# A change to a kernel

A Trainium2 kernel in Tile. Each change is traced through the code before it is run; then its result is given, and at the end why.

## The inputs

From the reference program:

~~~python
D_MODEL = 1024
BATCH = 1
SEQ = 1024
DEPTH = 1
DEC_BATCH = 1
DEC_SEQ = 2048
PAST_LEN = 128
GRID_W = 64
NA_HEADS = 8
NA_HEAD_DIM = 64
NA_WIDTH = NA_HEADS * NA_HEAD_DIM
WIN_R = 8
WIN_C = 16
Q_BLOCK_C = 16
K_BLOCK_C = 32
DN_HEADS = 4
DN_HEAD_DIM = 128
DN_WIDTH = DN_HEADS * DN_HEAD_DIM
CONV_K = 5
CHUNK = 64
N_DIR = 2
EPS = 1e-6
PROJ_SIZES = (3 * NA_WIDTH, NA_WIDTH, 3 * DN_WIDTH, DN_WIDTH, N_DIR * DN_HEADS, N_DIR * DN_HEADS, D_MODEL, D_MODEL)
D_IN = 3 * NA_WIDTH + NA_WIDTH + 3 * DN_WIDTH + DN_WIDTH + 2 * N_DIR * DN_HEADS + 2 * D_MODEL
kernel_name = "hybrid_natten_gdn_encoder"
_drawn_inputs = setup_inputs
def setup_inputs(seed: int = 0) -> dict:
    key = jax.random.key(seed)
    ks = jax.random.split(key, 14)
    nrm = jax.random.normal
    x_prompt = nrm(ks[0], (BATCH, SEQ, D_MODEL), jnp.float32)
    x_sample = nrm(ks[1], (DEC_BATCH, DEC_SEQ, D_MODEL), jnp.float32)
    norm_g = 1.0 + 0.02 * nrm(ks[2], (DEPTH, D_MODEL), jnp.float32)
    w_in = nrm(ks[3], (DEPTH, D_MODEL, D_IN), jnp.float32) * D_MODEL ** -0.5
    attn_q_norm_g = 1.0 + 0.02 * nrm(ks[4], (DEPTH, NA_HEAD_DIM), jnp.float32)
    attn_k_norm_g = 1.0 + 0.02 * nrm(ks[5], (DEPTH, NA_HEAD_DIM), jnp.float32)
    attn_rpb = 0.02 * nrm(ks[6], (DEPTH, NA_HEADS, 2 * WIN_R - 1, 2 * WIN_C - 1), jnp.float32)
    dn_conv_w = nrm(ks[7], (DEPTH, CONV_K, 3 * DN_WIDTH), jnp.float32) * CONV_K ** -0.5
    dn_a_log = jnp.log(jax.random.uniform(ks[8], (DEPTH, N_DIR, DN_HEADS), jnp.float32, minval=1.0, maxval=16.0))
    dt = jnp.exp(jax.random.uniform(ks[9], (DEPTH, N_DIR, DN_HEADS), jnp.float32,
                                    minval=math.log(1e-3), maxval=math.log(1e-1)))
    dn_dt_bias = dt + jnp.log(-jnp.expm1(-dt))
    dn_norm_g = 1.0 + 0.02 * nrm(ks[10], (DEPTH, DN_HEAD_DIM), jnp.float32)
    w_branch_a = nrm(ks[11], (DEPTH, NA_WIDTH, D_MODEL), jnp.float32) * NA_WIDTH ** -0.5
    w_branch_b = nrm(ks[12], (DEPTH, DN_WIDTH, D_MODEL), jnp.float32) * DN_WIDTH ** -0.5
    w_out = nrm(ks[13], (DEPTH, D_MODEL, D_MODEL), jnp.float32) * D_MODEL ** -0.5
    return {"x_prompt": x_prompt, "x_sample": x_sample, "norm_g": norm_g, "w_in": w_in,
            "attn_q_norm_g": attn_q_norm_g, "attn_k_norm_g": attn_k_norm_g, "attn_rpb": attn_rpb,
            "dn_conv_w": dn_conv_w, "dn_a_log": dn_a_log, "dn_dt_bias": dn_dt_bias, "dn_norm_g": dn_norm_g,
            "w_branch_a": w_branch_a, "w_branch_b": w_branch_b, "w_out": w_out}
def setup_inputs(seed=0):
    import zlib
    import numpy as np
    out = dict(_drawn_inputs(seed))
    spreads = {}
    factors = {'norm_g': 5.43,
     'attn_q_norm_g': 8.0,
     'attn_k_norm_g': 8.0,
     'attn_rpb': 112.337,
     'dn_norm_g': 23.926}
    for name, (base, spread) in spreads.items():
        noise = np.random.default_rng([zlib.crc32(name.encode()), seed]).standard_normal(out[name].shape)
        drawn = base * np.exp(spread * noise) if base else spread * noise
        out[name] = __import__('jax').numpy.asarray(drawn.astype(out[name].dtype))
    for name, factor in factors.items():
        out[name] = (out[name] * factor).astype(out[name].dtype)
    return out
~~~

## The kernel

This version passes the check below. Parts that the changes do not touch are left out, as marked.

~~~python
from contextlib import ExitStack
import numpy as np
import concourse.bass as bass
import concourse.tile as tile
from concourse import bass_isa, mybir
F32 = mybir.dt.float32
F16 = mybir.dt.float16
BF16 = mybir.dt.bfloat16
I32 = mybir.dt.int32
AF = mybir.ActivationFunctionType
ALU = mybir.AluOpType
AX = mybir.AxisListType
PSUM = bass.MemoryType.PSUM
# ... lines 14 to 34 left out
def emit(nc, tc, x_prompt, x_sample, norm_g, w_in, attn_q_norm_g, attn_k_norm_g, attn_rpb, dn_conv_w, dn_a_log,
         dn_dt_bias, dn_norm_g, w_branch_a, w_branch_b, w_out, cst, y_prompt, y_sample):
    class Pinned:
        def __init__(self, eng, on=False):
# ... lines 39 to 55 left out
                                          mybir.DependencyInfo(mybir.DependencyClass.NoSync, mybir.DependencyReason.DATA),
                                          reason="order")
                    self.last = i
                return i
            return call
    V, S, G, T, SY = (Pinned(e) for e in (nc.vector, nc.scalar, nc.gpsimd, nc.tensor, nc.sync))
    win = w_in[0]
    def pool(name, bufs=1, side=None, space=None):
        kw = {}
        if space is not None:
            kw["space"] = space
        if side is not None:
            kw["side"] = side
        p = tc.tile_pool(name=name, bufs=bufs, **kw)
        return p, p.__enter__()
    def close(p):
        p.__exit__(None, None, None)
    p_dr, dr = pool("dr", space=DRAM)
    p_cp, cp = pool("cp")
    ident = cp.tile([128, 128], F32, name="ident")
    SY.dma_start(ident, cst[:, 0:128])
    pg = cp.tile([128, 1], F32, name="pg")
    def pow2(m, p, s, k, V=V):
        V.tensor_scalar_max(m, m, 1e-30)
        V.tensor_scalar(p.bitcast(I32), m.bitcast(I32), 0x7F800000, None, op0=ALU.bitwise_and)
        V.tensor_scalar(s.bitcast(I32), p.bitcast(I32), -1.0, float((254 + k) << 23), op0=MUL, op1=ADD)
    def rpow(out, in_, halves, n):
        G.tensor_tensor(out, in_, halves[:, 0:1].to_broadcast([128, n]), op=ALU.pow)
    mhalf = cp.tile([128, 1], F32, name="mhalf")
    G.memset(mhalf, -0.5)
    def allmax(sm, m2, m, ps):
        n = m.shape[1]
        for a in range(0, n, ps[2]):
            c = min(ps[2], n - a)
            pm = ps[0].tile([128, ps[2], 128], F32, name="pm", tag=ps[1])
            for i in range(c):
                T.transpose(pm[:, i], m[:, a + i:a + i + 1].to_broadcast([128, 128]), ident)
            V.tensor_reduce(m2[:, a:a + c], pm[:, 0:c], axis=AX.X, op=MAX)
    def amax(m, t):
        V.tensor_reduce(m, t.rearrange("p k c -> p (k c)"), axis=AX.X, op=MAX, apply_absolute_value=True)
    def whl(hi, lo, st, s):
        S.activation(hi, st, AF.Identity, scale=s)
        V.scalar_tensor_tensor(lo, in0=st, scalar=s, in1=hi, op0=MUL, op1=SUB)
    def gemm(ps, whi, wlo, hh, hl, kt=8, c0=0, c1=128, t0=0, t1=512):
        for k in range(kt):
            T.matmul(ps, whi[:, k, c0:c1], hh[:, k, t0:t1], start=(k == 0), stop=False)
            T.matmul(ps, whi[:, k, c0:c1], hl[:, k, t0:t1], start=False, stop=False)
            T.matmul(ps, wlo[:, k, c0:c1], hh[:, k, t0:t1], start=False, stop=(k == kt - 1))
    HB = BLK // 2
    hdr = [dr.tile([128, 2, 2, 8, HB], F16, name=f"hdr{b}") for b in range(NB)]
    obd = [dr.tile([512, BLK], F32, name=f"obd{b}") for b in range(NB)]
    zad = [dr.tile([512, BLK], F32, name=f"zad{b}") for b in range(NB)]
    szd = [dr.tile([512, BLK], F32, name=f"szd{b}") for b in range(NB)]
    gtd = [dr.tile([16, 128, HB], F32, name=f"gtd{i}") for i in range(2 * NB)]
    blk_src = [x_sample[0, BLK * b:BLK * b + BLK, :] for b in range(4)] + \
              [x_prompt[0, BLK * b:BLK * b + BLK, :] for b in range(2)]
    stk = []
    def opn(*a, **k):
        q, t = pool(*a, **k)
        stk.append(q)
        return t
    abp = cp.tile([128, 8], F32, name="abp")
    pab, po_, sab, so_ = (abp[:, i:i + 1] for i in range(4))
    so4 = abp[:, 7:8]
    wt0 = dr.tile([128, 6 * 1024], F16, name="wt0")
    ud = dr.tile([48, 120, 32], F32, name="ud")
    wod = dr.tile([7, 128, 2, 4, 512], F16, name="wod")
    gg, pq, npq = (cp.tile([128, 1], F32, name=n) for n in ("gg", "pq", "npq"))
    zf = cp.tile([128, 8], F32, name="zf")
    def deltanet():
        SLOTS, UNITS, MOST, FIRST, LAST = 7, 33.5, 3000, (0, 4), (3, 5)
        sm = opn("sm", bufs=4)
        dcp = opn("dcp")
        wdp = opn("wdp", bufs=8)
        slot = opn("slot", bufs=SLOTS)
        wk = opn("wk", bufs=2)
        ps_tr = opn("ps_tr", bufs=2, space=PSUM)
        ps_sc = opn("ps_sc", bufs=3, space=PSUM)
        ps_lv = opn("ps_lv", bufs=1, space=PSUM)
        ps_mm = opn("ps_mm", bufs=2, space=PSUM)
# ... lines 136 to 149 stand in the diff
            for c in cs:
                for x in list(gens[c]):
                    if x[0] <= sn and (most is None or max(V.cost, S.cost) < most):
                        r = next(x[1], "end")
                        if r == "end":
                            gens[c].remove(x)
                        else:
                            x[0] = sn + (r or 1)
        def fill(u):
            while T.cost < u:
                if not next(filler, 0):
                    return
        def step_slot():
            nonlocal sn
            T.cost = V.cost = S.cost = 0.0
            for f, a in later.pop(sn, ()):
                f(*a)
            launch()
            advance("S")
            fill(0.25 * UNITS)
            advance("I")
            fill(0.5 * UNITS)
# ... lines 172 to 180 stand in the diff
            advance("F")
            fill(UNITS)
            sn += 1
        class Tile:
            def __init__(self, kind, i, c, h=0):
                self.kind, self.i, self.c, self.h, self.left, self.w, self.w_, self.half = kind, i, c, h, 12, None, None, 0
        GT = [(GA, GB)[i % 2] + 128 * (i // 2) for i in range(16)]
        gtile = iter([Tile("g", i, c) for i, c in enumerate(GT)])
        OFF = (0, 0, 0, 0, 3, 5, 7, 9)
        streams = [[Tile("r", i, c + 128 * h, h) for h in range(4)] for i, c in ((1, KB), (0, QB), (2, VB))]
        streams += [[Tile("z", i, c + 128 * h, h) for h in range(4)] for i, c in enumerate((ZB, ZA))]
        streams += [[next(gtile) for _ in range(4)] for _ in range(3)]
        for s in streams[:4]:
            s.append(next(gtile))
        tiles = [t for p in range(5) for s in streams for t in s[p:p + 1]]
        NT = len(tiles)
        for n, t in enumerate(tiles):
            t.n = n
        wsc, wfc = (dcp.tile([128, NT + 5], F32, name=n) for n in ("wsc", "wfc"))
        wm2 = dcp.tile([128, NT + 20, 2], F32, name="wm2")
        WD = 1
        c1 = dcp.tile([128, 8], F32, name="c1")
        gs, fba, dng, gm, dngz = c1[:, 0:1], c1[:, 1:2], c1[:, 2:3], c1[:, 3:4], c1[:, 4:8]
        grow = slot.tile([128, D], F32, name="grow", tag="KQ")
# ... lines 205 to 211 stand in the diff
        cw = dcp.tile([128, 60], F32, name="cw")
        nal = dcp.tile([128, 8], F32, name="nal")
        dtb = dcp.tile([128, 8], F32, name="dtb")
        def small():
            cwr = wk.tile([60, 128], F32, name="cwr", tag="gr", bufs=1)
            SY.dma_start(cwr, dn_conv_w[0].rearrange("t (g p) -> (t g) p", p=128))
            SY.dma_start(mask_, cst[:, 128:384])
            SY.dma_start(dng, dn_norm_g[0].rearrange("(p o) -> p o", o=1))
            SY.dma_start(nal, dn_a_log.rearrange("o d h -> o (d h)").to_broadcast([128, 8]))
            SY.dma_start(dtb, dn_dt_bias.rearrange("o d h -> o (d h)").to_broadcast([128, 8]))
            yield
            V.tensor_copy(mask.rearrange("p a b -> p (a b)"), mask_)
            cw_ps = ps_tr.tile([128, 512], F32, name="cw_ps", tag="tr")
            T.transpose(cw_ps[:, :60], cwr, ident[:60, :60])
            V.tensor_scalar_mul(cw, cw_ps[:, :60], 2.0)
            S.activation(nal, nal, AF.Exp)
            V.tensor_scalar_mul(nal, nal, -1.0)
        halves, rel = {}, {}
        def load_x(g):
            xt = slot.tile([128, D], F32, name="xt", tag="IT")
            SY.dma_start(xt, blk_src[g // 4][128 * (g % 4):128 * (g % 4) + 128, :])
            return xt
        def rms(xt):
            jk = slot.tile([128, D], BF16, name="jk", tag="Vt")
            ss = sm.tile([128, 2], F32, name="ss")
            ss, rs = ss[:, 0:1], ss[:, 1:2]
            S.activation(jk, xt, AF.Square, accum_out=ss)
            G.tensor_scalar(ss, ss, 1.0 / D, EPS, op0=MUL, op1=ADD)
            G.tensor_tensor(rs, ss, mhalf, op=ALU.pow)
            G.tensor_scalar(rs, rs, gs, 512.0, op0=MUL, op1=MUL)
            return rs
        def normalise(xt, rs):
            V.scalar_tensor_tensor(xt, in0=xt, scalar=rs, in1=grow, op0=MUL, op1=MUL)
        def transposed(xt, hh, t0):
            pts = []
            for half in range(2):
                pt = ps_sc.tile([128, 4, 128], F32, name="pt", tag="sc")
                for j in range(4):
                    k = 4 * half + j
                    T.transpose(pt[:, j, :], xt[:, 128 * k:128 * k + 128], ident)
                pts.append(pt)
                S.activation(hh[:, 4 * half:4 * half + 4, t0:t0 + 128], pt, AF.Copy)
            return pts
        def low_part(pts, hh, hl, t0):
            for half, pt in enumerate(pts):
                ks = slice(4 * half, 4 * half + 4)
                V.tensor_tensor(hl[:, ks, t0:t0 + 128], pt, hh[:, ks, t0:t0 + 128], op=SUB)
        def half_tiles():
            return tuple(hp.tile([128, 8, HB], F16, name=n) for n in ("hh", "hl"))
        ahead = []
        def rows():
            def group(g):
                if x2:
                    xt, rs = x2.pop(0)
                else:
                    xt = load_x(g)
                    yield 2
                    rs = rms(xt)
                    yield
                normalise(xt, rs)
                yield
                ahead.append((g, xt))
            for g in range(2, 24):
                while len(gens["H"]) + len(ahead) + len(live) > 4:
                    yield
                go("H", group(g))
                if g > 3:
                    yield
        def rows_h():
            for n in range(1, 12):
                while n > 1 and rel.get(n - 2, sn) >= sn:
                    yield
                t = half_tiles()
                b, j = divmod(n, 2)
                for i in range(2):
                    while not ahead:
                        yield
                    g, xt = ahead.pop(0)
                    pts = transposed(xt, t[0], 128 * i)
                    end(low_part, pts, *t, 128 * i)
# ... lines 292 to 297 left out
        def factors(a, b, ts):
# ... lines 299 to 304 left out
            for c in range(0, n, 4):
                pm = ps_tr.tile([128, 4, 128], F32, name="pm", tag="tr")
                for i in range(c, min(c + 4, n)):
                    T.transpose(pm[:, i - c], m[:, i:i + 1].to_broadcast([128, 128]), ident)
                pms.append(pm)
# ... lines 310 to 333 left out
        def staged(src, k):
            n = src.shape[0] // 256
            st = wk.tile([128, n, src.shape[1]], F32, name="wst", tag="xt", bufs=2)
# ... lines 337 to 358 left out
        wba = [dcp.tile([128, 8, 16], F16, name=f"wba{i}") for i in range(2)]
# ... lines 360 to 374 left out
        sb = wk.tile([128, 8, 16], F32, name="sb", tag="raw1")
        fba_ = []
        def beta_weights():
# ... lines 378 to 381 left out
            at(1, fba_.append, 1)
        def bias_table():
# ... lines 384 to 387 left out
            rp = wk.tile([120, 64], F32, name="rp", tag="gr", bufs=1)
# ... lines 389 to 404 left out
            for ct, off in enumerate((0, -8, -16)):
# ... lines 406 to 412 left out
        def weights(k):
# ... lines 414 to 419 left out
            extra = list(enumerate(extra, NT + 1))
# ... lines 421 to 458 left out
            outs.append(1)
# ... lines 460 to 464 left out
            for j, c in enumerate((QA, KA, VA)):
# ... lines 466 to 470 left out
                for i, st in enumerate(sts):
# ... lines 472 to 476 left out
        def out_blocks(k):
            def low(out, x, hi):
                V.scalar_tensor_tensor(out, in0=x, scalar=so4, in1=hi, op0=MUL, op1=SUB)
            for i in range(k, 16, 2):
                p, q = divmod(i, 4)
                st = wk.tile([128, 4, 128], F32, name="wst", tag="raw1", bufs=2)
                for j, (a, b) in enumerate(((0, 1), (0, 0), (1, 0), (1, 1))):
# ... lines 484 to 486 left out
                hi, lo = (wk.tile([128, 7, 128], F16, name="wos", tag=t, bufs=2) for t in ("raw0", "raw2"))
# ... lines 488 to 497 left out
                for j, t in enumerate((hi, lo)):
# ... lines 499 to 502 left out
        ba = dcp.tile([128, 8, 16], F32, name="ba")
# ... lines 504 to 508 left out
        def full(*f):
            zs.append(f)
            if not banks:
                for f in zs:
                    f[0](*f[1:])
                zs.clear()
# ... lines 515 to 529 left out
        def evacuate(t, n, pp):
            b, j = divmod(n, 2)
            f = wfc[:, t.n:t.n + 1]
            if t.kind == "r":
                if j == 0:
                    raws[t.h, b, t.i] = wk.tile([128, BLK + 4], F32, name=f"raw{t.i}")
# ... lines 536 to 540 left out
            th = wk.tile([128, HB], F32, name="thz", bufs=3)
# ... lines 542 to 551 left out
            zq.append(z)
            at(1, z)
        def raw_tables(n, hj):
            pb = halfbank()[:, 0:32].rearrange("p (a b) -> p a b", a=2)
            for c in range(2):
                cs = slice(128 * c, 128 * c + 128)
                for k in range(8):
                    T.matmul(pb[:, c, :], hj[0][:, k, cs], wba[0][:, k, :], start=(k == 0), stop=False)
                    T.matmul(pb[:, c, :], hj[0][:, k, cs], wba[1][:, k, :], start=False, stop=False)
                    T.matmul(pb[:, c, :], hj[1][:, k, cs], wba[0][:, k, :], start=False, stop=(k == 7))
# ... lines 562 to 567 left out
        def products():
            work, nxt, tabled = [], 0, 0
            while work or nxt < 60:
                while len(work) < 2 and nxt in halves:
                    act = []
                    for s, off in zip(streams, OFF):
                        i, r = divmod(nxt - off, 12)
                        if nxt >= off and i < len(s):
                            act.append((s[i], 12 - r))
                    if nxt < 12:
                        act.insert(0 if nxt % 2 else len(act), None)
                    work.append((nxt, halves.pop(nxt), act))
# ... lines 580 to 598 left out
                else:
                    t = x[0]
                    pp = halfbank()
                    for k in range(8):
                        T.matmul(pp, t.w[:, 0, k], hj[0][:, k], start=(k == 0), stop=False)
                        yield 1
                        T.matmul(pp, t.w[:, 0, k], hj[1][:, k], start=False, stop=False)
                        yield 1
                        T.matmul(pp, t.w[:, 1, k], hj[0][:, k], start=False, stop=(k == 7))
# ... lines 608 to 614 left out
        def tables(u):
            be, al = ba[:, :, 0:8], ba[:, :, 8:16]
            def tl(name, bufs=3):
                return wk.tile([128, 8, 8], F32, name=name, bufs=bufs)
# ... lines 619 to 629 left out
            tabs.append(t)
# ... lines 631 to 645 left out
            pc = ps_tr.tile([128, 2, 8, 8], F32, name="pc", tag="tr")
            T.matmul(pc[:, 0, :, 0:4], tri[:, 0, :], q[:, :, 0:4], start=True, stop=True)
            T.matmul(pc[:, 0, :, 4:8], tri[:, 1, :], q[:, :, 4:8], start=True, stop=True)
            T.matmul(pc[:, 1, :, :], tri[:, 2, :], q, start=True, stop=True)
# ... lines 650 to 658 left out
            pr = ps_tr.tile([128, 128], F32, name="pr", tag="tr")
            T.transpose(pr[:64, :], gc.rearrange("p a b -> p (a b)"), ident)
            gr = wk.tile([64, 128], F32, name="gr", tag="gr", bufs=1)
# ... lines 662 to 689 left out
        def operands(h, b):
# ... lines 691 to 709 left out
            def decays():
# ... lines 711 to 724 left out
                dec.append(1)
# ... lines 726 to 743 left out
            ptk = ps_tr.tile([128, 4, 128], F32, name="ptk", tag="tr")
            for c in range(4):
                T.transpose(ptk[:, c, :], sk[:, c, :], ident)
            nk = wk.tile([128, 4], F32, name="rqk", bufs=4)
# ... lines 748 to 761 left out
            pt = ps_tr.tile([128, 4, 128], F32, name="ptk2", tag="tr")
            for c in range(4):
                T.transpose(pt[:, c, :], o.kh[:, c, :], ident)
            S.activation(o.KQ[:, :, 0, :], pt, AF.Copy)
# ... lines 766 to 768 left out
            pn = ps_tr.tile([128, 4, 8], F32, name="pn", tag="tr")
            for c in range(4):
                T.matmul(pn[:, c, :], flat(rqt)[:, c, :], ones, start=True, stop=True)
            nq = wk.tile([128, 4], F32, name="rqk", bufs=4)
# ... lines 773 to 780 left out
            pt = ps_tr.tile([128, 4, 128], F32, name="ptv", tag="tr")
            for c in range(4):
                T.transpose(pt[:, c, :], sv[:, c, :], ident)
            S.activation(o.V, pt, AF.Copy, scale=0.5)
# ... lines 785 to 788 left out
            for c2 in range(2):
                gq = ps_tr.tile([128, 2, 2, 128], F32, name="gq", tag="tr")
                for j in range(2):
                    c = 2 * c2 + j
                    T.matmul(gq[:, j].rearrange("p a b -> p (a b)"), o.KQ[:, c, 0, :],
# ... lines 794 to 812 left out
        def mm32(out, lhsT, rhs, r, c):
            T.matmul(out, lhsT, rhs, start=True, stop=True, tile_position=(32 * r, 32 * c))
        def inverse(h, it):
# ... lines 816 to 818 left out
            X = wk.tile([128, 1056], F32, name="X", bufs=1)
            U = wk.tile([128, 1024], F32, name="YT", bufs=1)
            W = wk.tile([128, 704], F32, name="Yo", bufs=1)
# ... lines 822 to 827 left out
            S.activation(Xr[32:64], Ur[32:64].rearrange("p r k -> p k r"), AF.Copy)
# ... lines 829 to 831 left out
            GD = U[:, 0:256].rearrange("p (b c i) -> p b c i", b=4, c=8)
            A16 = U[:, 256:512].rearrange("p (c i) -> p c i", c=16)
            tmp = U[:, 512:1024]
            Y = W[:, 0:512].rearrange("p (c i) -> p c i", c=16)
            T1 = W[:, 512:640].rearrange("p (c i) -> p c i", c=8)
            O8 = W[:, 640:704].rearrange("p (c i) -> p c i", c=8)
            T8 = T1[:, :, 0:8]
            G.memset(U[:, 0:512], 0.0)
            G.memset(U[:, 0:256].rearrange("p (b r) -> p b r", b=4)[:, :, 0:64:9], 1.0)
            G.memset(Y[:, 0:12, 16:32], 0.0)
            yield
            Xb = X.rearrange("p (b r) -> p b r", b=4)
            def mulsum(out, x, y, n):
                t = tmp[:, 0:n[0] * n[1] * n[2]].rearrange("p (a b c) -> p a b c", a=n[0], b=n[1])
                V.tensor_tensor(t, x, y, op=MUL)
                V.tensor_reduce(out, t, axis=AX.X, op=ADD)
            for i in range(6, -1, -1):
                n = 8 - i
                mulsum(GD[:, :, i:, i], GD[:, :, i:, i:], Xb[:, :, None, 33 * i:32 * i + 8].to_broadcast([128, 4, n, n]), (4, n, n))
                if i in (4, 2, 0):
                    yield
            for h2 in range(2):
                S.activation(A16[:, 8 * h2:8 * h2 + 8, 8 * h2:8 * h2 + 8], GD[:, h2], AF.Copy)
                for q in range(2):
                    ps, cs = slice(64 * q, 64 * q + 64), slice(8 + 4 * h2, 12 + 4 * h2)
                    S.activation(Y[ps, cs, 16 + 8 * h2:24 + 8 * h2], GD[ps, 2 + h2, q::2, :], AF.Copy)
            for h2 in (1, 0):
                mulsum(T8, Xr[:, None, 16 * h2:16 * h2 + 8, 16 * h2 + 8:16 * h2 + 16].to_broadcast([128, 8, 8, 8]),
                       GD[:, 2 * h2 + 1, :, None, :].to_broadcast([128, 8, 8, 8]), (8, 8, 8))
                mulsum(O8 if h2 else A16[:, 8:16, 0:8], T8[:, :, None, :].to_broadcast([128, 8, 8, 8]),
                       GD[:, 2 * h2, None, :, :].rearrange("p o k i -> p o i k").to_broadcast([128, 8, 8, 8]), (8, 8, 8))
                yield
                if h2:
                    for q in range(2):
                        ps = slice(64 * q, 64 * q + 64)
                        S.activation(Y[ps, 12:16, 16:24], O8[ps, q::2, :], AF.Copy)
            for q in range(2):
                ps = slice(64 * q, 64 * q + 64)
                S.activation(Y[ps, 0:8, 0:16], A16[ps, q::2, :], AF.Copy)
            for n, (c0, nc_, nk) in enumerate(((0, 4, 8), (4, 2, 16), (6, 2, 16))):
                mulsum(T1[:, c0:c0 + nc_, :], Xr[:, None, 0:16, 16:16 + nk].to_broadcast([128, nc_, 16, nk]),
                       Y[:, 8 + c0:8 + c0 + nc_, None, 16:16 + nk].to_broadcast([128, nc_, 16, nk]), (nc_, 16, nk))
                if n:
                    yield
            for n, (c0, nc_, i0) in enumerate(((0, 8, 8), (0, 4, 0), (4, 4, 0))):
                mulsum(Y[:, 8 + c0:8 + c0 + nc_, i0:i0 + 8],
                       T1[:, c0:c0 + nc_, None, i0:16].to_broadcast([128, nc_, 8, 16 - i0]),
                       A16[:, None, i0:16, i0:i0 + 8].rearrange("p o k i -> p o i k").to_broadcast([128, nc_, 8, 16 - i0]),
                       (nc_, 8, 16 - i0))
                if n:
                    yield
            for d in range(2):
                for par in range(2):
                    p0 = 64 * par + 32 * d
                    SY.dma_start(rd[d].rearrange("c b (r2 two) k -> two (c b) r2 k", two=2)[par], Y[p0:p0 + 32])
            yield 1
            RR = wk.tile([128, 2, 512], F32, name="RR", tag="X", bufs=1)
            Rc, Rt = (RR[:, q].rearrange("p (d c k) -> p d c k", d=2, c=8) for q in range(2))
            SY.dma_start(Rc, rd.rearrange("d c b r k -> (b r) (d c) k").rearrange("p (d c) k -> p d c k", d=2))
            yield 2
            V.transpose(RR[:, 1], RR[:, 0])
            sl = lambda b: slice(32 * b, 32 * b + 32)
            parts = []
            for order in ((0, 0), (1, 1)), ((0, 1), (1, 0)):
                l = []
                for bi, d in order:
                    u = K()
                    u.d, u.E = d, ob[bi].P[:, d]
                    u.Pd, u.Qd = ((Rt, Rc)[x][:, d, 4 * bi:4 * bi + 4, :] for x in (d, 1 - d))
                    u.pairs = ((0, 1), (2, 3)) if d == 0 else ((1, 0), (3, 2))
                    u.qa, u.qb = u.pairs[0] if d == 0 else u.pairs[1]
                    u.A = 0 if d == 0 else 64
                    u.B = 64 - u.A
                    l.append(u)
                parts.append(l)
            for l in parts:
                for u in l:
                    for b in range(4):
                        if b % 2:
                            S.activation(u.E[sl(b), :, sl(b)], u.Pd[sl(b)], AF.Copy)
# ... lines 912 to 970 stand in the diff
        SS = {}
        def chain(h, prompt, d):
            blocks = [4, 5] if prompt else [0, 1, 2, 3]
            if d:
                blocks.reverse()
            cs = [(b, c) for b in blocks for c in (range(4) if d == 0 else range(3, -1, -1))]
            e, key = 4 * d + h, (prompt, d)
            for n, (b, c) in enumerate(cs):
                while (h, b // 2) not in invdone:
                    yield
                o = obs[h, b]
                tb, c8 = o.tb, 4 * o.bi + c
                col = lambda t: t[:, c8, e:e + 1]
                P, IT = o.P[:, d], o.IT[:, d]
                first_chunk, last_chunk, first_visit = n == 0, n == len(cs) - 1, d == o.d0
                while not first_visit and not o.seen[o.d0] & 1 << c:
                    yield
                M = o.P[:, o.d0, c, :]
                pk = ps_sc.tile([128, 4, 128], F32, name="pk", tag="sc")
                t = wk.tile([128, 128], F32, name="t", bufs=3)
                if not first_chunk:
                    S0 = SS[key]
                    T.matmul(pk[:, 0], o.KQ[:, c, 0, :], S0, start=True, stop=True)
                    T.matmul(pk[:, 1], o.KQ[:, c, 1, :], S0, start=True, stop=True)
                    V.scalar_tensor_tensor(t, in0=pk[:, 0], scalar=col(tb.egc), in1=o.V[:, c, :], op0=MUL, op1=SUB)
                else:
                    S.activation(t, o.V[:, c, :], AF.Copy, scale=-1.0)
                yield
                T.matmul(pk[:, 0], P[:, c, :], t, start=True, stop=True)
                if not last_chunk:
                    vn2 = wk.tile([128, 128], F32, name="vn2", bufs=3)
                    S.activation(vn2, pk[:, 0], AF.Identity, scale=col(tb.nbeg))
                vn = wk.tile([128, 128], F32, name="vn", bufs=3)
                S.activation(vn, pk[:, 0], AF.Identity, scale=col(tb.nbeta))
                if not first_chunk and first_visit:
                    S.activation(M, pk[:, 1], AF.Identity, scale=col(tb.egc))
                yield
                if not last_chunk:
                    T.matmul(pk[:, 2], o.kh[:, c, :], vn2, start=True, stop=True)
                T.matmul(pk[:, 3], IT[:, c, :], vn, start=True, stop=True)
                if first_chunk:
                    SS[key] = wk.tile([128, 128], F32, name=f"S{int(prompt)}{d}", bufs=1)
                    V.tensor_copy(SS[key], pk[:, 2])
                elif not last_chunk:
                    V.scalar_tensor_tensor(S0, in0=S0, scalar=col(tb.egl), in1=pk[:, 2], op0=MUL, op1=ADD)
                if not first_chunk and not first_visit:
                    V.scalar_tensor_tensor(M, in0=pk[:, 1], scalar=col(tb.egc), in1=M, op0=MUL, op1=ADD)
                if first_chunk and first_visit:
                    V.tensor_copy(M, pk[:, 3])
                else:
                    V.tensor_tensor(M, M, pk[:, 3], op=ADD)
                o.seen[d] |= 1 << c
                if o.seen == [15, 15]:
                    go("F", finish(o))
                yield
            chains[0] -= 1
        def finish(o):
            M = o.P[:, o.d0]
            ss = sm.tile([128, 4], F32, name="ssf", bufs=2)
            yield
            for c in range(4):
                S.activation(o.P[:, 1 - o.d0, c, :], M[:, c, :], AF.Square, accum_out=ss[:, c:c + 1])
            yield
            a = sm.tile([128, 4], F32, name="af", bufs=4)
            G.tensor_tensor(a, ss, o.rq, op=MUL)
            G.tensor_tensor(a, a, o.rq, op=MUL)
            G.tensor_scalar(a, a, 1.0 / 128, EPS, op0=MUL, op1=ADD)
            rpow(a, a, mhalf, 4)
            G.tensor_tensor(a, a, o.rq, op=MUL)
            yield 2
            for c in range(4):
                S.activation(M[:, c, :], M[:, c, :], AF.Identity, scale=a[:, c:c + 1])
            yield
            pt = ps_tr.tile([128, 4, 128], F32, name="ptf", tag="tr")
            for c in range(4):
                T.transpose(pt[:, c, :], M[:, c, :], ident)
            ot = M.rearrange("p c t -> p (c t)")
            S.activation(ot, pt.rearrange("p c t -> p (c t)"), AF.Identity, scale=dngz[:, o.h:o.h + 1])
            yield
            SY.dma_start(obd[o.b][128 * o.h:128 * o.h + 128, :], ot)
# ... lines 1051 to 1055 left out
        def launch():
# ... lines 1057 to 1073 left out
            if len(outs) == 1 and len(convdone) == 72:
                outs.append(1)
# ... lines 1076 to 1078 left out
            if n_bias and len(rel) > 24:
                go("W", bias_table())
                n_bias.clear()
# ... lines 1082 to 1084 left out
        for e in (T, V, S, G, SY):
# ... lines 1086 to 1095 left out
        V.tensor_reduce(gm, grow, axis=AX.X, op=MAX, apply_absolute_value=True)
# ... lines 1097 to 1108 left out
        pts.append(transposed(xs[1], t0[0], 128))
# ... lines 1110 to 1120 left out
        prologue.clear()
# ... lines 1122 to 1139 left out
        while 59 not in rel or any(todo.values()) or any(gens.values()) or later:
            step_slot()
        for e in (T, V, S, G, SY):
# ... lines 1143 to 1159 left out
    wk = opn("nwk", bufs=2)
# ... lines 1161 to 1167 left out
    def bias_tile(h, rt):
        nr = 16 if rt == 1 else 12
        bt = wk.tile([128, 3, nr * 32], F32, name="bt", tag="bt", bufs=BTB)
# ... lines 1171 to 1192 left out
    def pair_scales(w, V):
        fs = []
        for j in range(3):
            fs.append(sm.tile([128, 1], F32, name=f"fn{j}", bufs=2))
# ... lines 1197 to 1233 left out
    def next_pair(w):
        def done(j):
            def f(p):
                w.p[j] = p
                if j == 2:
                    pair_scales(w, VP)
            return f
        for j, c in enumerate((QA, KA, VA)):
            load_weights(XS[j], win[:, c + 128 * w.hp:c + 128 * w.hp + 128], w.hi[:, j], w.lo[:, j], done(j))
    TP, VP, SP = Pinned(T, PIN & 1), Pinned(V, PIN & 2), Pinned(S, PIN & 4)
# ... lines 1244 to 1255 left out
    def proj_parts(w, b, t, pp):
        qs = ne.tile([128, 384], F32, name="qs", bufs=QSB)
        SP.activation(qs, pp, AF.Copy, scale=2.0 ** -20)
# ... lines 1259 to 1261 left out
        SP.activation(vt[:, 0], qs[:, 256:384], AF.Copy)
# ... lines 1263 to 1273 left out
        def scale(ss):
            G.tensor_tensor(sq, qs[:, 0:256].rearrange("p (a b) -> p a b", a=4),
                            ss[:, :, None].to_broadcast([128, 4, 64]), op=MUL)
            w.sq.append(sq.rearrange("p a b -> p (a b)"))
# ... lines 1278 to 1280 left out
    def proj_tr(w, b, t2):
# ... lines 1282 to 1296 left out
        def high():
            SP.activation(qv(qh), pq_, AF.Identity, scale=gg)
            SP.activation(kh[:, bs], pt[:, 1], AF.Copy)
# ... lines 1300 to 1311 left out
    def unit_scores(u):
        w, b, cb = u.w, u.b, u.cb
# ... lines 1314 to 1316 left out
        u.kc = min(max(16 * cb - 8, 0), 32)
        if cb == 0:
            w.Os = wk.tile([128, 4, 128], F32, name="Os")
        u.Os = w.Os
        u.vw = wk.tile([128, 4, 256], F16, name="vw", bufs=4)
# ... lines 1322 to 1326 left out
        for n, (a, c) in enumerate(((0, 0), (0, 1), (1, 0))):
            for hd in range(2):
                hs = slice(64 * hd, 64 * hd + 64)
                TP.matmul(pS[hd][:, 0:N], qg[a][hs, 128 * cb:128 * cb + 128],
                          kg[c][hs, u.kr - rows0:u.kr - rows0 + u.nr, u.kc:u.kc + 32], start=(n == 0), stop=(n == 2))
        u.Sb = [wk.tile([128, 512], F32, name="Sb", bufs=SBB) for _ in range(2)]
        mx = sm.tile([128, 2], F32, name="mx")
        for hd in range(2):
            VP.tensor_tensor_reduce(out=u.Sb[hd][:, 0:N], in0=pS[hd][:, 0:N], in1=w.bts[hd][:, (0, 1, 1, 2)[cb], :], scale=1.0,
# ... lines 1336 to 1344 left out
    def unit_transpose(u, hd):
        w, N = u.w, 32 * u.nr
        if hd == 0:
            u.ph = [wk.tile([128, 512], F16, name="ph", bufs=PHB) for _ in range(2)]
            u.pl = [wk.tile([128, 512], F16, name="pl", bufs=PHB) for _ in range(2)]
            u.pT = [None, None]
        u.pT[hd] = pT = ps_T.tile([128, 512], F32, name="pT", tag="T")
        for j in range(u.nr // 4):
            TP.transpose(pT[:, 128 * j:128 * j + 128], u.Sb[hd][:, 128 * j:128 * j + 128], ident)
        SP.activation(u.ph[hd][:, 0:N], pT[:, 0:N], AF.Copy)
# ... lines 1355 to 1369 left out
    def unit_out(u):
        os = u.Os[:, u.cb].rearrange("p (h e) -> p h e", h=2)
        for hd in range(2):
            SP.activation(os[:, hd], u.po[:, hd, 1], AF.Identity, scale=u.rs[:, hd:hd + 1])
    def unit_sum(u):
        os = u.Os[:, u.cb].rearrange("p (h e) -> p h e", h=2)
        for hd in range(2):
            VP.scalar_tensor_tensor(os[:, hd], in0=u.po[:, hd, 0], scalar=u.rs[:, hd:hd + 1], in1=os[:, hd], op0=MUL, op1=ADD)
    def block_out(u):
        pO = ps_Q.tile([128, BLK], F32, name="pO", tag="Q")
        for cb in range(4):
            TP.transpose(pO.rearrange("p (r c) -> p r c", c=64)[:, :, 16 * cb:16 * cb + 16], u.Os[:, cb], ident)
        dst = lambda d: d[u.b][128 * u.w.hp:128 * u.w.hp + 128, :]
        ot = wk.tile([128, BLK], F32, name="otn", bufs=OTB)
# ... lines 1384 to 1407 left out
    for k in (slice(0, 4), slice(4, 8)):
        for i, t in enumerate((w.hi, w.lo)):
# ... lines 1410 to 1453 left out
    def parts(hi, lo, src, s):
        SP.activation(hi, src, AF.Identity, scale=s)
        VP.scalar_tensor_tensor(lo, in0=src, scalar=s, in1=hi, op0=MUL, op1=SUB)
    def merged(c, m):
        c.m = []
        for p in range(4):
            th = c.th[p // 2][:, 2 * (p % 2):2 * (p % 2) + 2]
            for e in range(2):
# ... lines 1462 to 1471 left out
                posts.append((gated, th[:, e], y))
            posts.append((blocks, c, m, p, th[:, :, 0], th[:, :, 1]))
# ... lines 1474 to 1476 left out
    def blocks(c, m, p, u, v):
# ... lines 1478 to 1483 left out
        splits.append((c, m, p, l, q))
# ... lines 1485 to 1488 left out
    def split(n):
        for _ in range(n):
            c, m, p, l, q = splits.pop(0)
            t = m(p)
            c.m.append((t[:, 0], t[:, 1]))
            for d, x in ((slice(0, 2), l[:, :, 0]), (slice(2, 3), l[:, 1:2, 1]), (slice(3, 7), q)):
                x_ = t[:, :, d] if len(x.shape) == 3 else t[:, :, d].rearrange("p i (a b) t -> p i a b t", a=2)
                parts(x_[:, 0], x_[:, 1], x, 2.0 ** -28)
    def output(c):
# ... lines 1498 to 1502 left out
        xt = [wk.tile([128, 2, 512], F32, name="xo", tag="st", bufs=4) for t in range(2)]
# ... lines 1504 to 1518 left out
        u = wk.tile([128, 2, 512], F32, name="u", tag="st", bufs=4)
# ... lines 1520 to 1553 left out
    units, B, C, E, sn, done, ripe = [], [], [], [], 0, 0, 0
    later = {}
    def at(n, eng, f, *a):
        later.setdefault((sn + n, eng), []).append((f, a))
    def run(eng):
        for f, a in later.pop((sn, eng), ()):
# ... lines 1560 to 1563 left out
    def slot(mm):
# ... lines 1565 to 1577 left out
        t = B.pop(0)[1] if B and B[0][0] <= sn else None
# ... lines 1579 to 1585 left out
        if t:
            C.append(t)
        run("dve1")
        post()
        for u in E:
            unit_exp(u)
        E.clear()
        if out and out.cb == 3:
# ... lines 1594 to 1596 left out
        if units and units[0][0] <= sn:
            u = units.pop(0)[1]
            unit_scores(u)
            E.append(u)
            B.append((sn + 2, u))
# ... lines 1602 to 1610 left out
    wkm = lambda p: wk.tile([128, 2, 7, 128], F16, name="mm", bufs=4)
    def begin(i, ns):
        cs_.append(chunk(i))
# ... lines 1614 to 1618 left out
    for hp_ in range(4):
# ... lines 1620 to 1624 left out
        for b, ats in ((4, ()), (5, (5, 4)), (0, ()), (1, (0,)), (2, (1,)), (3, (2, 3))):
# ... lines 1626 to 1636 left out
            for a in ats:
                for cb in range(4):
                    u = K()
                    u.w, u.b, u.cb = w, a, cb
                    units.append((sn + LA, u))
# ... lines 1642 to 1651 left out
    while units or B or C or later:
# ... lines 1653 to 1661 left out
    wk = opn("pwk", bufs=2)
# ... lines 1663 to 1669 left out
    def run_merged(g, ps):
        for n, _ in enumerate(g, 1):
# ... lines 1672 to 1679 left out
    for n in range(12):
        ps = cs_[n + 2].steps if n == 0 else iter(())
        if 0 < n < 10:
            cs_.append(chunk(order[n + 2]))
# ... lines 1684 to 1688 left out
        for k, _ in enumerate(output(cs_[n])):
# ... lines 1690 to 1717 left out
~~~

## The check

Each version is built for the chip and then run in the instruction-level simulator with its race detector on. The run must end, and the outputs must be finite and agree with the reference within bounds. A version can fail by a data race, a semaphore race, a deadlock, NaN or inf, wrong values, a read of memory that it has not written, or a refusal by the build. The simulator fills memory that was never written with NaN and refuses most reads of bytes that still belong to an earlier tile. Tile gives a tile its slot at its first write; tiles of one tag take their slots in the order in which the code first writes them, while other ready work may be reordered; a deadlock over slots is found when the kernel is built.

## Change 1, to the kernel above

~~~diff
--- before.py
+++ after.py
@@ -136,14 +136,12 @@
         hp = opn("hp", bufs=2, side="right")
         TR = (ps_tr, "tr", 4)
         sn = 0
-        later, mids, ends_ = {}, [], []
+        later, ends_ = {}, []
         gens = {c: [] for c in "SOIFHW"}
         def at(n, f, *a):
             later.setdefault(sn + n, []).append((f, a))
         def end(f, *a):
             ends_.append((f, a))
-        def mid(f, *a):
-            mids.append((f, a))
         def go(c, g):
             gens[c].append([sn, g])
         def advance(cs, most=None):
@@ -172,9 +170,6 @@
             advance("WH")
             advance("O", MOST)
             fill(0.75 * UNITS)
-            for f, a in mids:
-                f(*a)
-            mids.clear()
             for f, a in ends_:
                 f(*a)
             ends_.clear()
@@ -205,7 +200,7 @@
         mask = dcp.tile([128, 2, 128], BF16, name="mask")
         mask_ = slot.tile([128, 256], F32, name="mask_", tag="IT")
         ones = dcp.tile([128, 8], F32, name="ones")
-        Q64 = dcp.tile([128, 4, 64], F32, name="Q64")
+        Q64 = dcp.tile([128, 2, 4, 64], F32, name="Q64")
         G.memset(ones, 1.0)
         G.memset(wm2, 0.0)
         G.memset(Q64, 0.0)
@@ -912,59 +907,60 @@
                         else:
                             V.tensor_copy(u.E[sl(b), :, sl(b)], u.Pd[sl(b)])
             yield
-            def level1(l, lv, Z):
+            lv = ps_lv.tile([128, 4, 4, 32], F32, name="lv", tag="lv")
+            ZZ = wk.tile([128, 768], F32, name="ZZ", tag="YT", bufs=1)
+            Z = ZZ[:, 0:256].rearrange("p (n c k) -> p n c k", n=2, c=4)
+            Z2 = ZZ[:, 256:768].rearrange("p (n c k) -> p n c k", n=2, c=4)
+            def known(n, l):
+                for u in l:
+                    ca, cb = 32 * u.qa - u.A, 32 * u.qb - u.A
+                    V.tensor_copy(Q64[sl(u.qa), n, :, ca:ca + 32], u.Qd[sl(u.qa)])
+                    V.tensor_copy(Q64[sl(u.qb), n, :, cb:cb + 32], u.Qd[sl(u.qb)])
+            for n, l in enumerate(parts):
                 for c in range(4):
                     for u in l:
                         for (a, b) in u.pairs:
-                            mm32(lv[sl(b), 0, c, :], u.E[sl(a), c, sl(b)], u.Qd[sl(a), c, :], a, b)
-                S.activation(Z, lv[:, 0], AF.Copy)
-                for u in l:
-                    ca, cb = 32 * u.qa - u.A, 32 * u.qb - u.A
-                    V.tensor_copy(Q64[sl(u.qa), :, ca:ca + 32], u.Qd[sl(u.qa)])
-                    V.tensor_copy(Q64[sl(u.qb), :, cb:cb + 32], u.Qd[sl(u.qb)])
-            def level2(l, lv, Z):
+                            mm32(lv[sl(b), n, c, :], u.E[sl(a), c, sl(b)], u.Qd[sl(a), c, :], a, b)
+            S.activation(Z, lv[:, 0:2], AF.Copy)
+            known(0, parts[0])
+            yield
+            for n, l in enumerate(parts):
                 for c in range(4):
                     for u in l:
-                        mm32(lv[sl(u.qb), 2, c, :], u.Pd[sl(u.qb), c, :], Z[sl(u.qb), c, :], u.qb, u.qb)
-                for u in l:
-                    ca = 32 * u.qa - u.A
-                    S.activation(Q64[sl(u.qb), :, ca:ca + 32], lv[sl(u.qb), 2], AF.Copy)
-            def level2e(l, lv, Z):
+                        mm32(lv[sl(u.qb), 2 + n, c, :], u.Pd[sl(u.qb), c, :], Z[sl(u.qb), n, c, :], u.qb, u.qb)
+            lve = ps_tr.tile([128, 4, 4, 32], F32, name="lve", tag="tr")
+            for n, l in enumerate(parts):
                 for c in range(4):
                     for u in l:
                         for (a, b) in u.pairs:
-                            mm32(lv[sl(a), 1, c, :], Z[sl(b), c, :], u.Pd[sl(b), c, :], b, a)
+                            mm32(lve[sl(a), n, c, :], Z[sl(b), n, c, :], u.Pd[sl(b), c, :], b, a)
+            for u in parts[0]:
+                ca = 32 * u.qa - u.A
+                S.activation(Q64[sl(u.qb), :, :, ca:ca + 32], lv[sl(u.qb), 2:4], AF.Copy)
+            for n, l in enumerate(parts):
                 for u in l:
                     for (a, b) in u.pairs:
-                        S.activation(u.E[sl(a), :, sl(b)], lv[sl(a), 1], AF.Copy)
-            def level3(l, Z2):
-                lv = ps_tr.tile([128, 4, 64], F32, name="lv3", tag="tr")
+                        (S.activation if n else V.tensor_copy)(u.E[sl(a), :, sl(b)], lve[sl(a), n], *((AF.Copy,) if n else ()))
+            known(1, parts[1])
+            yield
+            lv3 = ps_tr.tile([128, 2, 4, 64], F32, name="lv3", tag="tr")
+            for n, l in enumerate(parts):
                 for c in range(4):
                     for u in l:
                         A, B = u.A, u.B
-                        T.matmul(lv[B:B + 64, c, :], u.E[A:A + 64, c, B:B + 64], Q64[A:A + 64, c, :], start=True, stop=True)
-                V.tensor_copy(Z2, lv)
-            def level4(l, Z2):
-                lv = ps_tr.tile([128, 4, 64], F32, name="lv4", tag="tr")
+                        T.matmul(lv3[B:B + 64, n, c, :], u.E[A:A + 64, c, B:B + 64], Q64[A:A + 64, n, c, :], start=True, stop=True)
+            V.tensor_copy(Z2, lv3)
+            yield
+            lv4 = ps_tr.tile([128, 2, 4, 64], F32, name="lv4", tag="tr")
+            for n, l in enumerate(parts):
                 for c in range(4):
                     for u in l:
                         A, B = u.A, u.B
-                        T.matmul(lv[A:A + 64, c, :], Z2[B:B + 64, c, :], u.E[B:B + 64, c, B:B + 64], start=True, stop=True)
+                        T.matmul(lv4[A:A + 64, n, c, :], Z2[B:B + 64, n, c, :], u.E[B:B + 64, c, B:B + 64], start=True, stop=True)
+            for n, l in enumerate(parts):
                 for u in l:
-                    V.tensor_copy(u.E[u.A:u.A + 64, :, u.B:u.B + 64], lv[u.A:u.A + 64])
-            for l in parts:
-                Z = wk.tile([128, 4, 32], F32, name="Z", bufs=1)
-                lv = ps_lv.tile([128, 4, 4, 32], F32, name="lv", tag="lv")
-                level1(l, lv, Z)
-                yield
-                level2(l, lv, Z)
-                mid(level2e, l, lv, Z)
-                yield
-                Z2 = wk.tile([128, 4, 64], F32, name="Z2", bufs=1)
-                level3(l, Z2)
-                yield
-                level4(l, Z2)
-                yield
+                    V.tensor_copy(u.E[u.A:u.A + 64, :, u.B:u.B + 64], lv4[u.A:u.A + 64, n])
+            yield
             invdone[h, it] = True
             invbusy[0] = False
         visits, live, chains = {}, set(), [0]
~~~

### Trace

1. The diff, hunk by hunk.
- Hunk 1: `mids` and `mid` are removed; Python scheduling only.
- Hunk 2: the `mids` drain in `step_slot` is removed.
- Hunk 3: `Q64` grows from [128,4,64] to [128,2,4,64] fp32, 1 KiB to 2 KiB per partition; the memset covers all of it.
- Hunk 4: both parts are merged per level. `lv` (ps_lv, one bank) holds level 1 in slots 0,1 and level 2 in slots 2,3. New are `lve` [128,4,4,32], `lv3` and `lv4` [128,2,4,64] on tag "tr", and `ZZ` [128,768] on tag "YT", replacing `Z` and `Z2`.

2. Unit values. d=0: pairs (0,1),(2,3), qa=0, qb=1, A=0, B=64. d=1: pairs (1,0),(3,2), `qa, qb = pairs[1]` = 3,2, A=64, B=0. parts[0] = (bi0,d0),(bi1,d1); parts[1] = (bi0,d1),(bi1,d0). Each part has one unit of each d.

3. Shapes and space. `lve`: 4·4·32·4 = 2048 B. `lv3`, `lv4`: 2·4·64·4 = 2048 B. Each is one bank, so PSUM stays at 2+3+1+2 = 8 banks. `ZZ` is 3072 B inside the 4096 B "YT" slot. SBUF: `Q64` +1024 B, old `Z` (512 B) and `Z2` (1024 B) go, a net decrease. `Z`: 256 = 2·4·32; `Z2`: 512 = 2·4·64. `V.tensor_copy(Z2, lv3)` matches in shape.

4. Does `ZZ` on tag "YT" deadlock or read stale bytes? `U = wk.tile([128, 1024], F32, name="YT", bufs=1)` holds the single slot. Its last readers are the `mulsum` calls through `tmp` and `A16`, which precede the `rd` DMAs and `RR`. The first write of `ZZ` is `S.activation(Z, lv[:, 0:2], ...)`, after those. No `U` view is used later in the printed lines. The next `inverse` first writes `U` after `invbusy[0] = False`, which follows the lv4 matmuls that last read `Z2`; the lines that test `invbusy` are left out. The handoff is acyclic. `Z` is written on all 128 partitions before level 2, `Z2` whole before level 4.

5. Level 1 coverage. For each n, c: d0 writes quadrants 1,3 and d1 writes 0,2, so `lv[:, 0:2]` is fully written for n=0,1, c=0..3. Each matmul has start=True, stop=True, so clearing written-bits loses no sum and leaves data.

6. Row tiles within the `lv` bank. The Trainium skill, "PSUM — Partial Sum Buffer", states that two TensorE writes from different row tiles of one tiling mode into one bank × quadrant collide. Level 1 maps output quadrant to row tile: q1←row 0, q3←row 2, q0←row 1, q2←row 3. The map depends on d only, so n=0 and n=1 use the same row per quadrant. Level 2 writes q1 from row 1 and q2 from row 2, which differ from level 1's rows. These matmuls read `Z[sl(u.qb), n, c, :]`, written by the ScalarE copy that waits for all level-1 matmuls, so a semaphore chain separates them.

7. Level 2e. Output `lve[sl(a)]` with tile position (b,a): q0←row 1, q2←row 3, q1←row 0, q3←row 2, the same for both n. Is this in conflict with level 2 (q1←row 1, q2←row 2), now issued back to back? The old code put both in `lv` and separated them through `mid`. The line `lve = ps_tr.tile(...)` closes it: another pool, another bank. Slots 0,1 of `lve` are written on all four quadrants; slots 2,3 are neither written nor read.

8. The merged Q64 copy. For u in parts[0]: d0 gives ca=0, `Q64[32:64, :, :, 0:32] ← lv[32:64, 2:4]`; d1 gives ca=96−64=32, `Q64[64:96, :, :, 32:64] ← lv[64:96, 2:4]`. Both n have a d0 unit writing quadrant 1 and a d1 unit writing quadrant 2 at slot 2+n, with identical ca. Shapes are [32,2,4,32] on both sides, three free dims, fp32.

9. `known`. d0: ca=0, cb=32, writing `Q64[0:32,n,:,0:32]` and `Q64[32:64,n,:,32:64]`. d1: ca=32, cb=0, writing `Q64[96:128,n,:,32:64]` and `Q64[64:96,n,:,0:32]`. These are disjoint from step 8. The remaining blocks, [0:32, 32:64] and [96:128, 0:32], are never written after `G.memset(Q64, 0.0)` and stay zero. `known(1, ...)` is written before the yield that precedes lv3. Both copies have a single SBUF input.

10. Two engines read `lve`: VectorE for n=0, ScalarE for n=1, same bank, same quadrants. The same skill page says read against read collides too. Both accesses are to one tile, and Tile serialises any same-bank pair of two engines within a tensor, so the ScalarE copies wait for the VectorE ones. The call forms are `V.tensor_copy(out, in)` and `S.activation(out, in, AF.Copy)`, both valid. The reads of `lv[.., 2:4]` are ScalarE only, in a different bank.

11. Value order on `u.E`. The four units own four distinct E regions (P[bi][:, d]). Level 1 reads `E[sl(a), c, sl(b)]`, level 2e overwrites that block later in program order, and Tile tracks the write-after-read. Level 3 reads `E[A:A+64, c, B:B+64]`; level 4 reads `E[B:B+64, c, B:B+64]`, which holds pair blocks written by the level-2e copies one or two yields earlier; the final copy overwrites `E[A:, :, B:]` after level 3 read it. Per unit the sequence equals the old one, so interleaving the parts changes no value.

12. Row tiles in lv3 and lv4. lv3: d0 writes partitions 64:128 from rows 0:64, d1 writes 0:64 from rows 64:128. lv4: d0 writes 0:64 from rows 64:128, d1 writes 64:128 from rows 0:64. Each half has one row tile for both n, although n=1 lists d1 first. Both tiles are fully written before their VectorE reads. lv4 depends on `Z2`, hence on all of lv3.

13. "tr" slots (bufs=2). `lve`, `lv3`, `lv4` are each written and read within one generator segment, with no yield between first write and last read. Their release depends only on earlier program-order work, so they add no cycle as long as a "tr" slot can come free for their first write. A reused bank waits on the previous tile's readers through the release.

14. Python scheduling. The removed `mid` took no semaphore with it; its only printed caller was the removed loop, and callers in left-out lines cannot be checked. This section drops from 8 yields to 4, so `invdone` is set earlier. `chain` waits on `invdone`, set after the last E copies. Whether left-out slot logic depends on the old duration cannot be seen.

15. Weighing. No printed line yields a certain fault. The riskiest new accesses are the two-engine read of `lve`, closed by both reads being on one tile, and the back-to-back level 2 and 2e matmuls, closed by `lve = ps_tr.tile(...)`. A residual risk is a slot deadlock from the shifted schedule or from `ZZ` on "YT" in left-out lines. The forecast is a pass.

Verdict before the run: it passes the check (chance of passing: 80 in 100).

### Result

The version passed the check.

## Why change 1 passed

A near version failed with a data race:

~~~text
PsumBankConflict: PSUM bank conflict (core 0): PE WRITE(lv_3729) and the earlier PE WRITE(lv_3729) both use PSUM bank 5, partitions 64-95, and nothing orders them: the earlier instruction is PE instruction #4346 and engine PE is only synchronized with PE instructions through #4338. PSUM collision: two Tensor Engine matmuls from different row tiles (stationary operands at SBUF partitions 64 and 96, tiling mode 32x32) write the same PSUM bank quadrant (partitions 64-95 and 64-95) without ordering. The PE array runs different row tiles of one tiling mode concurrently; on trn2 this is NRT error 1004 (PSUM_COLLISION) at 4 or more fp32 columns per matmul and silently wrong sums at 1-2 columns.
[cut]
~~~

From that version to this one:

~~~diff
--- before.py
+++ after.py
@@ -928,16 +928,18 @@
                 for c in range(4):
                     for u in l:
-                        mm32(lv[sl(u.qb), n, c, :], u.Pd[sl(u.qb), c, :], Z[sl(u.qb), n, c, :], u.qb, u.qb)
+                        mm32(lv[sl(u.qb), 2 + n, c, :], u.Pd[sl(u.qb), c, :], Z[sl(u.qb), n, c, :], u.qb, u.qb)
+            lve = ps_tr.tile([128, 4, 4, 32], F32, name="lve", tag="tr")
+            for n, l in enumerate(parts):
                 for c in range(4):
                     for u in l:
                         for (a, b) in u.pairs:
-                            mm32(lv[sl(a), 2 + n, c, :], Z[sl(b), n, c, :], u.Pd[sl(b), c, :], b, a)
+                            mm32(lve[sl(a), n, c, :], Z[sl(b), n, c, :], u.Pd[sl(b), c, :], b, a)
             for u in parts[0]:
                 ca = 32 * u.qa - u.A
-                S.activation(Q64[sl(u.qb), :, :, ca:ca + 32], lv[sl(u.qb), 0:2], AF.Copy)
+                S.activation(Q64[sl(u.qb), :, :, ca:ca + 32], lv[sl(u.qb), 2:4], AF.Copy)
             for n, l in enumerate(parts):
                 for u in l:
                     for (a, b) in u.pairs:
-                        (S.activation if n else V.tensor_copy)(u.E[sl(a), :, sl(b)], lv[sl(a), 2 + n], *((AF.Copy,) if n else ()))
+                        (S.activation if n else V.tensor_copy)(u.E[sl(a), :, sl(b)], lve[sl(a), n], *((AF.Copy,) if n else ()))
             known(1, parts[1])
             yield
~~~

Merging the two parts put the level-2 and level-2e matmuls into one generator segment. Both read `Z`, so only the first of them waits on the ScalarE copy, and the rest follow in TensorE queue order alone.

The deciding rule stands in the message and in the Trainium skill, "PSUM — Partial Sum Buffer", which agree: TensorE writes from different row tiles of one tiling mode into one bank × quadrant, without ordering, collide, whatever the columns.

In the near version both levels wrote `lv`. Level 2 for d=1 has `u.qb` = 2 and writes partitions 64-95 from the row tile at partition 64. Level 2e for d=0, pair (2,3), `mm32(lv[sl(a), 2 + n, c, :], Z[sl(b), n, c, :], ...)`, writes partitions 64-95 from the row tile at partition 96. These match the partitions 64 and 96 of the message, so they are likely the pair.

The line `lve = ps_tr.tile([128, 4, 4, 32], F32, name="lve", tag="tr")` gives level 2e another bank. Inside `lve` each quadrant has one row tile: q0←1, q1←0, q2←3, q3←2. Level 2 still shares `lv` with level 1 from other rows, protected by `S.activation(Z, lv[:, 0:2], AF.Copy)`, which follows all level-1 matmuls and feeds level 2. The original kernel kept both levels in `lv`, but the ScalarE read into `Q64` stood between them and ordered them. The chip itself: not run.

The trace in hindsight. Step 7 decided it: it asked whether level 2 and level 2e collide by row tile and closed the question with `lve = ps_tr.tile(...)`; step 6 closed level 1 against level 2. Step 7's "separated them through `mid`" is incomplete: `mid` only delayed tracing; the order came from the ScalarE read of `lv` traced between the two levels.

Step 14's count, "drops from 8 yields to 4", is right: the old loop had 2 × 4 = 8, and the new code has 3 between levels plus a final `yield`; 

Steps 4 and 14 rested on left-out lines. The pass settles the doubts about `ZZ` on "YT", stray `mid` callers and slot deadlock.

To carry over. When a change merges tiled matmul stages into one run, list for each PSUM tile which row tile writes each 32-partition quadrant; two row tiles of one tiling mode on one bank × quadrant need separate PSUM tiles, another engine's access ordering them, or a wait or an explicit drain between them, since disjoint columns do not help.
